# A change to a kernel

A Trainium2 kernel in Tile. Each change is traced through the code before it is run; then its result is given, and at the end why.

## The inputs

From the reference program:

~~~python
D_MODEL = 2048
BATCH = 1
SEQ = 256
DEPTH = 2
N_MIXERS = 2
N_MLA_LAYERS = (DEPTH + 1) // 2
N_SSM_LAYERS = DEPTH // 2
D_FF = 4 * D_MODEL
RMS_EPS = 1e-6
MLA_HEADS = 16
QK_NOPE_DIM = 128
QK_ROPE_DIM = 64
QK_HEAD_DIM = QK_NOPE_DIM + QK_ROPE_DIM
V_HEAD_DIM = 128
Q_LORA_RANK = 512
KV_LORA_RANK = 512
MLA_IN_DIM = Q_LORA_RANK + KV_LORA_RANK + QK_ROPE_DIM
ROPE_THETA = 10000.0
Q_BLOCK = 128
SSM_EXPAND = 2
SSM_D_INNER = SSM_EXPAND * D_MODEL
SSM_HEAD_DIM = 64
SSM_HEADS = SSM_D_INNER // SSM_HEAD_DIM
SSM_GROUPS = 8
SSM_HEADS_PER_GROUP = SSM_HEADS // SSM_GROUPS
SSM_STATE = 128
SSM_CONV_WIDTH = 4
SSM_CHUNK = 256
SSM_CONV_DIM = SSM_D_INNER + 2 * SSM_GROUPS * SSM_STATE
SSM_IN_DIM = SSM_D_INNER + SSM_CONV_DIM + SSM_HEADS
kernel_name = "hybrid_mla_mamba2_sqrelu_trunk"
~~~

The reference program's inputs, by name, type and shape:

~~~text
x: float32 [1, 256, 2048]
positions: int32 [1, 256]
mix_norm_g: float32 [2, 2048]
mlp_norm_g: float32 [2, 2048]
mlp_w_in: float32 [2, 2048, 8192]
mlp_w_out: float32 [2, 8192, 2048]
mla_w_in: float32 [1, 2048, 1088]
mla_q_norm_g: float32 [1, 512]
mla_w_uq: float32 [1, 512, 3072]
mla_kv_norm_g: float32 [1, 512]
mla_w_ukv: float32 [1, 512, 4096]
mla_qk_norm_q: float32 [1, 192]
mla_qk_norm_k: float32 [1, 192]
mla_w_o: float32 [1, 2048, 2048]
ssm_w_in: float32 [1, 2048, 10304]
ssm_conv_w: float32 [1, 4, 6144]
ssm_conv_b: float32 [1, 6144]
ssm_dt_bias: float32 [1, 64]
ssm_a_log: float32 [1, 64]
ssm_d: float32 [1, 64]
ssm_norm_g: float32 [1, 4096]
ssm_w_out: float32 [1, 4096, 2048]
~~~

## The kernel

This version passes the check below. Parts that the changes do not touch are left out, as marked.

~~~python
import math
from contextlib import ExitStack
import numpy as np
import concourse.bacc as bacc
import concourse.bass as bass
import concourse.tile as tile
from concourse import bass_utils, mybir
F32 = mybir.dt.float32
F32R = mybir.dt.float32r
I32 = mybir.dt.int32
AF = mybir.ActivationFunctionType
ALU = mybir.AluOpType
AX = mybir.AxisListType
PSUM = bass.MemoryType.PSUM
P = 128
S = 256
# ... lines 17 to 22 left out
GROUPS = 8
SCALE = HD ** -0.5
# ... lines 25 to 28 left out
def inv_two_pi_parts():
# ... lines 30 to 32 left out
    for _ in range(5):
# ... lines 34 to 36 left out
        parts.append(float(part))
# ... lines 38 to 45 left out
class Flow:
# ... lines 47 to 63 left out
    def halves(self, raw, n, step=None):
# ... lines 65 to 67 left out
        for o in range(0, n, step or n):
            v = slice(o, o + (step or n))
            self.last = nc.scalar.activation(h[:, v], raw[:, v], AF.Copy)
            nc.vector.tensor_tensor(lo[:, v], raw[:, v], h[:, v].bitcast(F32), ALU.subtract)
        return h, lo
    def narrow_halves(self, raw):
        nc = self.nc
        out = []
        for q, p in enumerate(("wh", "wl")):
# ... lines 77 to 79 left out
            nc.scalar.activation(v[:, :, 0], w, AF.Copy)
            nc.vector.tensor_tensor(v[:, :, 1], w, v[:, :, 0].bitcast(F32), ALU.subtract)
            out.append(t)
# ... lines 83 to 88 left out
    def next(self, key):
# ... lines 90 to 94 left out
        return u, self.split.pop(j)
# ... lines 96 to 106 left out
def classical(key, src, nk=4, n=512):
    def units(flow):
# ... lines 109 to 112 left out
        for k in range(0, nk, 2):
            ld = Load("raw", src[:, k * n:(k + 2) * n])
            first = key == ("ain", "q", 0)
            out.append(Unit(key, 2, n, [ld], lambda ld=ld, f=first: flow.halves(ld.tile, 2 * n, 512 if f else None)))
# ... lines 117 to 130 left out
        add = lambda out, a, b: nc.vector.tensor_tensor(st[out].tile, st[a].tile, st[b].tile, ALU.add)
# ... lines 132 to 156 left out
class Trunk:
    def __init__(self, tc, ctx, d, out):
        self.tc, self.nc, self.d, self.out = tc, tc.nc, d, out
        nc = self.nc
        pool = lambda name, bufs, **kw: ctx.enter_context(tc.tile_pool(name=name, bufs=bufs, **kw))
# ... lines 162 to 175 left out
    def name(self, s):
        self.uid += 1
        return f"{s}_{self.uid}"
    def later(self, n, fn):
        self.queue.append([n, fn])
# ... lines 181 to 208 left out
    def rsqrt(self, ssq, n, width, eps=EPS, scale=None):
# ... lines 210 to 214 left out
    def square_sum(self, src, acc, scale=1.0):
        n = src.shape[-1]
        junk = self.scratch()
        self.nc.scalar.activation(junk[:, :n], src, AF.Square, scale=scale, accum_out=acc)
    def split_out(self, h, lo, src):
        self.nc.scalar.activation(h, src, AF.Copy)
        self.nc.vector.tensor_tensor(lo, src, h.bitcast(F32), ALU.subtract)
    def transposes(self, src, h, lo, t, wide=True):
        sl = slice(t * P, (t + 1) * P)
# ... lines 224 to 229 left out
    def block(self, keys, lhs, n=512, accs=None, first=True, last=True):
        nc = self.nc
        if accs is None:
            accs = [self.acc_tile() for _ in range(2)]
# ... lines 234 to 266 left out
    def from_tiles(self, tiles, off=0):
        def lhs(kt, t):
            h, lo = tiles[(kt + off) // 4]
            sl = slice(t * P, (t + 1) * P)
# ... lines 271 to 281 left out
    def finalize(self, nb, accs, wide=True):
# ... lines 283 to 286 left out
        elif nb % 2 == 0:
            for t in range(2):
                self.nx[nb // 2, t] = [self.ktile(self.xtp).rearrange("p a b -> p (a b)").rearrange("p (k n) -> p k n", n=P)
                                       for _ in range(2)]
        for t in range(2):
# ... lines 292 to 296 left out
            nc.vector.tensor_tensor(x, accs[t], x, ALU.add)
            xg = self.scratch()
            nc.vector.tensor_tensor(xg, x, g, ALU.mult)
            self.square_sum(x, self.nx_ssq[:, t * 4 + nb:t * 4 + nb + 1])
            self.later(0, lambda h=h, lo=lo, xg=xg: self.transposed(xg, h, lo, wide))
    def boundary_end(self):
        self.xT = self.nx
        self.set_rstd(self.nx_ssq)
    def set_rstd(self, ssq):
        tot = self.stat(2)
        self.nc.vector.tensor_reduce(tot, ssq.rearrange("p (t n) -> p t n", t=2), AX.X, ALU.add)
        r = self.rsqrt(tot, 2, D)
        keep = self.rs_pool[self.phase % 2]
        self.phase += 1
        self.nc.gpsimd.tensor_copy(keep[:, 0:2], r)
        self.nc.gpsimd.tensor_scalar(keep[:, 2:4], r, 0.5, None, ALU.mult)
        self.rs = [keep[:, t:t + 1] for t in range(2)]
        self.rsh = [keep[:, 2 + t:3 + t] for t in range(2)]
    def add_residual(self, nb, accs):
        for t in range(2):
            x = self.x[t][nb]
            self.nc.vector.tensor_tensor(x, accs[t], x, ALU.add)
    def start(self, seq):
        nc, d = self.nc, self.d
        self.flow = Flow(nc, self.wp, seq, (6, 3))
        cst = self.c.tile([P, C_END], F32, name="cst")
        self.cst = cst
        self.ident = cst[:, C_ID:C_ID + P]
        self.mhalf = self.c.tile([P, 16], F32, name="mhalf")
        warm = self.s2.tile([P, 512], F32R, tag="s2", name="warm")
        nc.vector.memset(warm.bitcast(F32), 1.0)
        bank = self.sm.tile([P, 512], F32, tag="sm", name="warmed")
        for _ in range(WARM):
            nc.tensor.matmul(bank, warm[:, :P], warm, start=True, stop=True)
        nc.gpsimd.memset(self.mhalf, -0.5)
        nc.scalar.dma_start(cst[:, C_G0:C_GQ], d["cst"][:, C_G0:C_GQ])
        nc.scalar.activation(self.stat(1), self.mhalf[:, :1], AF.Copy)
        raws = [self.ktile(self.k4, F32) for _ in range(4)]
        parts = [(0, slice(k, k + 1)) for k in range(4)] + [(1, slice(0, 2)), (1, slice(2, 4)), (2, slice(0, 4)), (3, slice(0, 4))]
        def some_x():
            j, k = parts.pop(0)
            nc.sync.dma_start(raws[j][:, k], d["xT"][j][:, k])
        self.flow.load(2, ((0, 512), (512, 1024)), some_x)
        for u in range(3, 7):
            some_x()
            self.flow.load(u)
        self.pos = self.c.tile([P, 2], I32, name="pos")
        self.x = [[self.res.tile([P, 512], F32, name=f"x{t}{n}") for n in range(4)] for t in range(2)]
        self.rs_pool = [self.c.tile([P, 4], F32, name=f"rs{i}") for i in range(2)]
        self.phase = 0
        self.xT = [(self.ktile(self.xtp), self.ktile(self.xtp)) for _ in range(4)]
        def split_x(j, ks):
            h, lo = self.xT[j]
            for k in ks:
                g = cst[:, C_G0 + 4 * j + k:C_G0 + 4 * j + k + 1]
                if (j, k) == (0, 0):
                    nc.vector.tensor_scalar(h[:, k], raws[j][:, k], g, None, ALU.mult)
                else:
                    nc.scalar.activation(h[:, k], raws[j][:, k], AF.Copy, scale=g)
                nc.vector.scalar_tensor_tensor(lo[:, k], raws[j][:, k], g, h[:, k].bitcast(F32), ALU.mult, ALU.subtract)
        split_x(0, (0,))
        self.flow.convert(1)
        split_x(0, (1, 2))
        self.flow.convert(2)
        split_x(0, (3,))
        self.flow.load(7)
        nc.sync.dma_start(cst[:, :C_G0], d["cst"][:, :C_G0])
        nc.sync.dma_start(cst[:, C_GQ:], d["cst"][:, C_GQ:])
        nc.sync.dma_start(self.pos, d["pos"])
        split_x(1, range(4))
        ssq = self.stat(8)
        self.later(0, lambda: split_x(2, range(4)))
        self.later(1, lambda: split_x(3, range(4)))
        def stats(n):
            for t in range(2):
                nc.sync.dma_start(self.x[t][n], d["x"][t * P:(t + 1) * P, n * 512:(n + 1) * 512])
                self.square_sum(self.x[t][n], ssq[:, t * 4 + n:t * 4 + n + 1])
            if n == 3:
                self.set_rstd(ssq)
        for n, at in enumerate(X_AT):
# ... lines 377 to 383 stand in the diff
            self.mlp_body(mp, layer, gain)
    def combinations(self, mp, xa):
        nc = self.nc
        f, S = {}, {}
        def whole(i, t):
            pool = "rx" if len(f) < 3 else "ry"
            f[i, t] = self.flow.pools[pool].tile([P, 1024], F32, tag=pool, name=self.name("xf"))
            h, lo = (v.rearrange("p k n -> p (k n)").bitcast(F32) for v in xa[i, t])
            nc.vector.tensor_tensor(f[i, t], h, lo, ALU.add)
            return f[i, t]
        def put(name, src, pool):
            S[name] = [(self.ktile(self.xtp).rearrange("p a b -> p (a b)") if pool is None else
                        pool.tile([P, 1024], F32R, name=self.name("s" + name))).rearrange("p (k n) -> p k n", n=P)
                       for _ in range(2)]
            self.split_out(*[v.rearrange("p k n -> p (k n)") for v in S[name]], src)
        def less(out, a, b):
            nc.vector.tensor_tensor(out, a, b, ALU.subtract)
            return out
        def one():
            a21, a11 = whole(0, 1), whole(0, 0)
            a22 = whole(1, 1)
            less(a22, a21, a22)
            put("N5", a22, mp)
            f["s1"] = a22
        def two():
            put("N7", less(f[0, 1], f[0, 1], f[0, 0]), mp)
            put("N6", less(f[0, 0], f[0, 0], f["s1"]), mp)
            a12 = whole(1, 0)
            less(a12, a12, f[0, 0])
        def three():
            put("N3", f[1, 0], None)
        return S, (one, two, three)
    def mlp_body(self, mp, layer, gain):
        nc = self.nc
        xa, rs = self.xT, self.rs
        us = {}
        def hidden(r, pp, j, t):
            nc.scalar.activation(r, r, AF.Square)
            if (pp, j) not in us:
                us[pp, j] = (self.ktile(self.k4), self.ktile(self.k4))
            h, lo = us[pp, j]
            return lambda wide: self.transposes(r, h, lo, t, wide)
        def relu(src, t):
            r = self.scratch()
            nc.scalar.activation(r, src, AF.Relu, scale=rs[t])
            return r
        def lhs_x(kt, t):
            return [v[:, kt % 8] for v in xa[kt // 8, t]]
        def lhs_u(pp):
            return self.from_tiles([us[pp, 0], us[pp, 1]])
        S, steps = self.combinations(mp, xa)
        S["M1"], S["N4"], S["M2"] = xa[0, 0], xa[1, 1], xa[1, 0]
        out, bank, v, count = {}, {}, {}, {}
        due = []
        at = [0.0, 0.0]
        def when(us, fn):
            due.append((at[0] + us, fn))
        def move(us):
            at[0] += us
            for e in [e for e in due if e[0] <= at[0]]:
                due.remove(e)
                e[1]()
        def turn(r, p, j, t, us):
            fn = hidden(r, p, j, t)
            at[1] = max(at[0] + us, at[1] + TR_GAP)
            due.append((at[1], lambda: fn(False)))
        def pair_of_banks(pool):
            return [pool.tile([P, 512], F32, tag=pool.name, name=self.name(pool.name)) for _ in range(2)]
        def products(accs, key, lhs, kt, first, last):
            u, (h, lo) = self.flow.next(key)
            for q in range(2):
                k = 2 * kt + q
                wh, wl = h[:, q * 512:(q + 1) * 512], lo[:, q * 512:(q + 1) * 512]
                for t, b in enumerate(accs):
                    ah, al = lhs(k, t)
                    nc.tensor.matmul(b, ah, wh, start=first and q == 0, stop=False)
                    nc.tensor.matmul(b, ah, wl, start=False, stop=False)
                    nc.tensor.matmul(b, al, wh, start=False, stop=last and q == 1)
        sub = lambda o, a, b: nc.vector.tensor_tensor(o, a, b, ALU.subtract)
        plus = lambda o, a, b: nc.vector.tensor_tensor(o, a, b, ALU.add)
        def relu_in_place(r, t):
            nc.scalar.activation(r, r, AF.Relu, scale=rs[t])
            return r
        def after(name, p):
            if name == "M1":
                v["m1"] = self.scratch()
                nc.scalar.activation(v["m1"], bank["M1"], AF.Copy)
            elif name in ("N5", "N6"):
# ... lines 472 to 474 left out
                w, c, e = (self.scratch() for _ in range(3))
# ... lines 476 to 494 left out
        for tok in tokens:
            key = (tok[0], layer) + tok[1:]
            if tok[0] == "s":
                _, p, name, d = tok
# ... lines 499 to 505 left out
                products([bank[name]], key, lambda k, t: [x[:, k] for x in S[name]], d,
# ... lines 507 to 510 left out
            elif tok[0] == "c":
                _, p, j, o = tok
# ... lines 513 to 523 left out
            else:
                _, p, nb, o = tok
# ... lines 526 to 528 left out
                if o == 3:
                    self.add_residual(nb, out.pop(nb))
# ... lines 531 to 535 left out
        for nb in range(4):
            keys = [("mo", layer, 7, nb, q) for q in range(2)]
            if gain is None and nb == 3:
                self.last_block(keys, lhs_u(7))
                break
# ... lines 541 to 543 left out
            else:
                for t in range(2):
                    self.result(t, nb, slice(0, 512), accs[t])
# ... lines 547 to 552 left out
    def last_block(self, keys, lhs):
        units = [(wh, wl) for key in keys for nk, wh, wl, end in self.flow.piece(key)]
        for t, cols in ((0, slice(0, 512)), (1, slice(0, 256)), (1, slice(256, 512))):
# ... lines 556 to 563 left out
    def rope_tables(self, mp):
        nc = self.nc
        self.cc = mp.tile([P, 4, 64], F32, name="cc")
        self.ss = mp.tile([P, 4, 64], F32, name="ss")
        posf = self.stat(2)
        nc.vector.tensor_copy(posf, self.pos)
        ang = mp.tile([P, 2, 2, 32], F32, name="ang")
        inv = self.cst[:, C_INV:C_INV + 32]
        raw = mp.tile([P, 2, 32], F32, name="angr")
        for t in range(2):
            nc.vector.tensor_scalar(raw[:, t], inv, posf[:, t:t + 1], None, ALU.mult)
        hi = mp.tile([P, 2, 32], F32R, name="angh")
        nc.vector.tensor_copy(hi, raw)
        nc.vector.tensor_copy(ang[:, 0], hi.bitcast(F32))
        nc.vector.tensor_tensor(ang[:, 1], raw, hi.bitcast(F32), ALU.subtract)
        a2 = ang.rearrange("p a t f -> p (a t f)")
        tot = mp.tile([P, 128], F32, name="angs")
        pr = mp.tile([P, 128], F32, name="angp")
        rd = mp.tile([P, 128], F32, name="angq")
        def fraction(v, c=MAGIC):
            nc.vector.tensor_scalar(rd, v, c, c, ALU.add, ALU.subtract)
            nc.vector.tensor_tensor(v, v, rd, ALU.subtract)
# ... lines 586 to 598 left out
        nc.vector.tensor_scalar(rd[:, 0:64], f, MAGIC, MAGIC, ALU.add, ALU.subtract)
        nc.vector.tensor_tensor(f, f, rd[:, 0:64], ALU.subtract)
        nc.vector.tensor_scalar(f, f, 0.4999999, -0.4999999, ALU.min, ALU.max)
        self.later(3, lambda: self.rope_trig(mp, f, pr))
    def rope_trig(self, mp, f, pr):
# ... lines 604 to 606 left out
        with self.tc.issue_after(self.flow.last.ins):
            nc.scalar.activation(sn, f, AF.Sin, scale=2 * math.pi)
            nc.scalar.activation(cs, f, AF.Sin, scale=math.pi)
# ... lines 610 to 620 left out
    def rope(self, mp, x):
# ... lines 622 to 624 left out
        a = mp.tile([P, 4, 64], F32, tag="ropea", name=self.name("ra"), bufs=1).rearrange("p (t h) f -> p t h f", t=2)[:, :, 0:m]
        b = mp.tile([P, 4, 64], F32, tag="ropeb", name=self.name("rb"), bufs=1).rearrange("p (t h) f -> p t h f", t=2)[:, :, 0:m]
# ... lines 627 to 630 left out
    def latent(self, accs, gain, tiles):
        nc = self.nc
        ssq = self.stat(2)
        for t in range(2):
            self.square_sum(accs[t], ssq[:, t:t + 1], scale=self.rs[t])
# ... lines 636 to 640 left out
        for t in range(2):
            cn = self.scratch()
            nc.vector.scalar_tensor_tensor(cn, accs[t], r2[:, t:t + 1], g, ALU.mult, ALU.mult)
            fns.append(lambda t=t, cn=cn: self.transposes(cn, tiles[0], tiles[1], t))
        return fns
    def mla(self, gain):
        nc, d = self.nc, self.d
        with ExitStack() as ctx:
            mp = ctx.enter_context(self.tc.tile_pool(name="mla", bufs=1, reuse_waits="tile"))
            self.mla_body(mp, gain)
    def mla_body(self, mp, gain):
        nc, d = self.nc, self.d
        cq = [mp.tile([P, 4, 256], F32R, name=f"cq{i}") for i in range(2)]
        ckv = [mp.tile([P, 4, 256], F32R, name=f"ckv{i}") for i in range(2)]
        ir = mp.tile([P, P], F32R, name="ir")
        mr = mp.tile([P, P], F32R, name="mr")
        def setup():
            nc.scalar.activation(ir, self.ident, AF.Copy)
            nc.scalar.activation(mr, self.cst[:, C_MQ:C_MQ + P], AF.Copy)
            self.rope_tables(mp)
# ... lines 661 to 665 left out
        kro = mp.tile([P, 2, 64], F32, name="kro")
        krss = mp.tile([P, 4], F32, name="krss")
        kraw = mp.tile([P, 2, 64], F32, name="kraw")
# ... lines 669 to 677 left out
        self.rope(mp, kro.unsqueeze(2))
# ... lines 679 to 681 left out
        oT = [(self.ktile(self.k4), self.ktile(self.k4)) for _ in range(4)]
        U = [dict() for _ in range(UNITS)]
# ... lines 684 to 692 left out
        def q_norm(u):
            accs, r = U[u]["q"], U[u]["qr"]
            qn = mp.tile([P, 2, 2 * HD], F32, tag="qn", name=f"qn{u}", bufs=2)
# ... lines 696 to 701 left out
            self.rope(mp, qn[:, :, 256:384].rearrange("p t (h f) -> p t h f", h=2))
            U[u]["qn"] = qn
        def s0kv(u):
            accs = self.block([("ukv", u)], ckvT)
            v = mp.tile([P, 2, 2, P], F32, tag="v", name=f"v{u}", bufs=3)
# ... lines 707 to 711 left out
            for t in range(2):
                nc.scalar.activation(v[:, t].rearrange("p h f -> p (h f)"), accs[t][:, 256:512], AF.Copy)
            U[u]["kv"], U[u]["kr"], U[u]["v"] = accs, self.rsqrt(tot, 4, HD), v
        def k_norm(u):
            accs, r = U[u]["kv"], U[u]["kr"]
            kn = mp.tile([P, 2, 2 * HD], F32, tag="kn", name=f"kn{u}", bufs=2)
            for t in range(2):
                for h in range(2):
# ... lines 720 to 722 left out
                    nc.scalar.activation(kn[:, t, 256 + h * 64:320 + h * 64], kro[:, t], AF.Copy, scale=rc)
            U[u]["kn"] = kn
        def s1(u, name):
# ... lines 726 to 730 left out
            for i in range(2):
# ... lines 732 to 739 left out
                if i and name == "q":
                    for h in range(2):
                        r = slice(64 * h, 64 * h + 64)
                        nc.scalar.activation(dst[r, 2 + h], b[r, 0:256], AF.Copy)
                elif (i == 0) == (name == "q"):
                    nc.vector.tensor_copy(dst[:, 2 * i:2 * i + parts], v)
                else:
                    nc.scalar.activation(dst[:, 2 * i:2 * i + parts], v, AF.Copy)
            U[u][name + "T"] = dst
        def s2(u):
# ... lines 750 to 753 left out
            for h in range(2):
# ... lines 755 to 765 left out
                for i, (a, z) in enumerate(spans):
                    j = 2 * h + i
                    nc.scalar.activation(p[:, h * 384 + a:h * 384 + z], b[:, a:z], AF.Exp, bias=nm[:, j:j + 1],
                                         scale=SCALE, accum_out=sm[:, j:j + 1])
# ... lines 770 to 775 left out
        def s3(u):
            p = U[u]["p"]
            pT = self.ktile(self.xtp, F32).rearrange("p a b -> p (a b)")
            for h in range(2):
                b = self.bank()
                for i in range(3):
                    nc.tensor.transpose(b[:, i * P:(i + 1) * P], p[:, h * 384 + i * P:h * 384 + (i + 1) * P], self.ident)
                if h == 0:
                    nc.vector.tensor_copy(pT[:, 0:384], b[:, 0:384])
                else:
                    nc.scalar.activation(pT[:, 384:768], b[:, 0:384], AF.Copy)
            U[u]["pT"] = pT
        def s4(u):
            pT, v = U[u]["pT"], U[u]["v"]
            b = self.bank()
            for h in range(2):
                o = h * 256
                nc.tensor.matmul(b[:, o:o + 256], v[:, 0, h], pT[:, h * 384:h * 384 + 256], start=True, stop=False)
                nc.tensor.matmul(b[:, o + P:o + 256], v[:, 1, h], pT[:, h * 384 + 256:h * 384 + 384], start=False, stop=True)
            h, lo = oT[u // 2]
            k = (u % 2) * 2
            self.split_out(h[:, k:k + 2], lo[:, k:k + 2], b.rearrange("p (k n) -> p k n", k=2))
            U[u].clear()
        lhs = self.from_tiles(oT)
        wo = lambda nb, qs: [("wo", q, nb) for q in qs]
        def wob(nb, q, accs=None):
            return self.block(wo(nb, [q]), self.from_tiles(oT, 4 * q), accs=accs, first=q == 0, last=q == 3)
        s0q(0)
        s0q(1)
        q_stats(0)
        q_stats(1)
        for fn in lat:
            fn()
        q_norm(0)
        q_norm(1)
        for u in range(UNITS):
            if 0 < u and u + 1 < UNITS:
                s0q(u + 1)
                q_stats(u + 1)
            if u == UNITS - 1:
                a0 = wob(0, 0)
            if u >= 2:
                s3(u - 2)
            if u >= 1:
                s1(u - 1, "k")
            if 0 < u and u + 1 < UNITS:
                q_norm(u + 1)
            s0kv(u)
            if u >= 2:
                s4(u - 2)
            if u >= 1:
                s2(u - 1)
            s1(u, "q")
            k_norm(u)
        self.boundary_begin(gain, True)
        a1 = wob(1, 0)
        s1(UNITS - 1, "k")
        s3(UNITS - 2)
        wob(0, 1, a0)
        s4(UNITS - 2)
        s2(UNITS - 1)
        wob(1, 1, a1)
        s3(UNITS - 1)
        wob(0, 2, a0)
        s4(UNITS - 1)
        wob(1, 2, a1)
        wob(0, 3, a0)
        self.finalize(0, a0)
        wob(1, 3, a1)
        self.finalize(1, a1)
        for nb in (2, 3):
            self.finalize(nb, self.block(wo(nb, range(4)), lhs))
        self.boundary_end()
    def ssm(self, gain):
        with ExitStack() as ctx:
            sp = ctx.enter_context(self.tc.tile_pool(name="ssm", bufs=1, reuse_waits="tile"))
            dp = ctx.enter_context(self.tc.tile_pool(name="cum", bufs=1, space=bass.MemoryType.DRAM))
            self.ssm_body(sp, dp, gain)
    def ssm_body(self, sp, dp, gain):
        nc, d, cst = self.nc, self.d, self.cst
        xT = self.from_tiles(self.xT)
        rs, rsh = self.rs, self.rsh
        rs2 = self.rs_pool[(self.phase - 1) % 2][:, 0:2]
        tri = sp.tile([P, 256], F32, name="tri")
        aneg = sp.tile([P, 64], F32, name="aneg")
# ... lines 861 to 870 stand in the diff
        far = [None] * GROUPS
        def setup():
            nc.vector.tensor_copy(tri[:, 0:P], cst[:, C_TRI:C_TRI + P])
            nc.gpsimd.memset(tri[:, P:256], 1.0)
            nc.scalar.activation(aneg, cst[:, C_ALOG:C_ALOG + 64], AF.Exp)
        self.later(0, setup)
        def conv(ev, ct, dst, lag, after):
            def half(j):
                b = self.bank(early[0])
                for k in range(2):
                    for t in range(2):
                        o = k * 256 + t * P
                        nc.tensor.transpose(b[:, o:o + P], ev[t][:, (2 * j + k) * P:(2 * j + k + 1) * P], self.ident)
                a = self.scratch()
                for k in range(2):
                    c = ct + 2 * j + k
                    wc = lambda i: cst[:, C_CW + 4 * c + i:C_CW + 4 * c + i + 1]
                    s, o = b[:, k * 256:(k + 1) * 256], a[:, k * 256:(k + 1) * 256]
                    nc.scalar.activation(o, s, AF.Identity, bias=cst[:, C_CB + c:C_CB + c + 1], scale=wc(3))
                    for i in (2, 1, 0):
                        m = 3 - i
                        nc.vector.scalar_tensor_tensor(o[:, m:256], s[:, 0:256 - m], wc(i), o[:, m:256], ALU.mult, ALU.add)
                th = self.scratch()
                nc.scalar.activation(th, a, AF.Tanh, scale=0.5)
                nc.vector.scalar_tensor_tensor(dst(j), th, 1.0, a, ALU.add, ALU.mult)
            self.later(lag, lambda: half(0))
            self.later(lag + 1, lambda: half(1))
            if after:
                self.later(lag + 5, after)
        def evac(accs):
            ev = []
            for t in range(2):
                e = self.scratch()
                nc.scalar.activation(e, accs[t], AF.Copy, scale=rs[t])
                ev.append(e)
            return ev
        def bc_block(name, i):
            accs = self.block([("si", name, i, q) for q in range(4)], xT)
            t = self.ktile(self.k4, F32)
            fm[name, i] = t
            conv(evac(accs), (32 if name == "B" else 40) + 4 * i,
                 lambda j: t[:, 2 * j:2 * j + 2].rearrange("p a b -> p (a b)"), 0, None)
        def dt_block():
            self.narrow_block(("si", "dt", 0, 0), self.xT, dt_chain)
        def dt_chain(b):
            v, e, s, z, q = (sp.tile([P, 2, 64], F32, name=f"dt{i}") for i in range(5))
            for t in range(2):
                nc.vector.scalar_tensor_tensor(v[:, t], b[:, t * 64:(t + 1) * 64], rs[t], cst[:, C_DTB:C_DTB + 64],
                                               ALU.mult, ALU.add)
            nc.scalar.activation(e, v, AF.Abs)
            nc.scalar.activation(e, e, AF.Exp, scale=-1.0)
            nc.vector.tensor_scalar(s, e, 2.0, None, ALU.add)
            nc.vector.reciprocal(s, s)
            nc.vector.tensor_tensor(s, s, e, ALU.mult)
            nc.vector.tensor_tensor(z, s, s, ALU.mult)
            nc.vector.tensor_scalar(q, z, 1.0 / 17, None, ALU.mult)
            for c in (15, 13, 11, 9, 7, 5, 3):
                nc.vector.scalar_tensor_tensor(q, q, 1.0 / c, z, ALU.add, ALU.mult)
            nc.vector.scalar_tensor_tensor(q, q, 1.0, s, ALU.add, ALU.mult)
            nc.vector.tensor_scalar(v, v, 0.0, None, ALU.max)
            nc.vector.scalar_tensor_tensor(dt, q, 2.0, v, ALU.mult, ALU.add)
            la = sp.tile([P, 2, 64], F32, name="la")
            for t in range(2):
                nc.vector.scalar_tensor_tensor(la[:, t], dt[:, t], -1.0, aneg, ALU.mult, ALU.mult)
            cum = sp.tile([64, S], F32, name="cum")
            def cums():
                b = self.bank(False)
# ... lines 938 to 944 stand in the diff
                for t in range(2):
                    nc.tensor.transpose(b[:, t * 64:(t + 1) * 64], cum[:, t * P:(t + 1) * P], self.ident[:64, :64])
                nc.tensor.matmul(b[:, 128:192], tri[:, P:256], la[:, 0], start=True, stop=True)
                nc.vector.tensor_scalar(ncum.rearrange("p t h -> p (t h)"), b[:, 0:128], -1.0, None, ALU.mult)
                for t in range(2):
                    nc.vector.tensor_tensor(edge[:, t], b[:, 128:192], ncum[:, t], ALU.add)
                nc.scalar.activation(edge[:, 0], edge[:, 0], AF.Exp)
                nc.scalar.activation(edge[:, 1], edge[:, 1], AF.Exp, scale=-1.0)
                nc.vector.tensor_tensor(edge[:, 0], edge[:, 0], dt[:, 0], ALU.mult)
                nc.vector.tensor_scalar(edge[:, 1], edge[:, 1], 2.0, None, ALU.mult)
            self.later(2, cums)
        def cb_group(g):
            B, C = fm["B", g // 4][:, g % 4], fm["C", g // 4][:, g % 4]
# ... lines 958 to 967 stand in the diff
            ev = evac(accs)
            fmx = [None, None]
            def dst(j):
# ... lines 971 to 977 stand in the diff
                        o = (k % 2) * 256 + t * P
                        nc.tensor.transpose(b[:, k * P:(k + 1) * P], fmx[k // 2][:, o:o + P], self.ident)
# ... lines 980 to 1026 stand in the diff
                        if t:
                            nc.gpsimd.tensor_tensor(x, x, far[g], ALU.add)
                        nc.vector.scalar_tensor_tensor(x, x, 0.5, y[t], ALU.mult, ALU.add)
                    ready.add(g)
            self.later(1, product)
        yT = [None] * GROUPS
        def z_block(g):
            accs = self.block([("si", "z", g, q) for q in range(4)], xT)
            ng = self.gain_tile(d["sng"][g])
            ssq = self.stat(2)
            ws = []
            for t in range(2):
                w = self.scratch()
                nc.scalar.activation(w, accs[t], AF.Tanh, scale=rsh[t])
                nc.vector.scalar_tensor_tensor(w, w, 1.0, accs[t], ALU.add, ALU.mult)
                ws.append(w)
            yT[g] = (self.ktile(self.k4), self.ktile(self.k4))
            def gate():
                if g not in ready:
                    self.later(0, gate)
                    return
                for t in range(2):
                    x = xg[g][t]
                    nc.gpsimd.tensor_tensor(x, ws[t], x, ALU.mult)
                    self.square_sum(x, ssq[:, t:t + 1], scale=rs[t])
                rr = self.rsqrt(ssq, 2, 512, 4 * EPS)
                r = self.stat(2)
                nc.vector.tensor_tensor(r, rr, rs2, ALU.mult)
                for t in range(2):
                    nc.vector.scalar_tensor_tensor(ws[t], xg[g][t], r[:, t:t + 1], ng, ALU.mult, ALU.mult)
                    self.later(0, lambda t=t: self.transposes(ws[t], yT[g][0], yT[g][1], t, False))
                self.later(0, lambda: gated.add(g))
            self.later(1, gate)
        def o_block(i, nb):
            assert 2 * i in gated and 2 * i + 1 in gated
            return self.block([("so", 2 * i + q, nb) for q in range(2)], self.from_tiles(yT[2 * i:2 * i + 2]))
        bc_block("B", 0)
        dt_block()
        bc_block("B", 1)
        bc_block("C", 0)
        bc_block("C", 1)
        for g in range(GROUPS):
            self.later(2 + g % 2 + 4 * (g // 2), lambda g=g: cb_group(g))
        self.pump = pump
        for step in SSM_ORDER:
            kind, i = step[0], int(step[1])
            if step == "x2":
                early[0] = False
            if kind == "x":
                x_block(i)
            elif kind == "z":
                z_block(i)
            elif i < 3:
                for nb in range(4) if len(step) == 2 else ((0, 1) if step[2] == "a" else (2, 3)):
                    self.add_residual(nb, o_block(i, nb))
            else:
                self.boundary_begin(gain, True)
                for pair in ((0, 1), (2, 3)):
                    accs = {}
                    for nb in pair:
                        accs[nb] = self.block([("so", 6, nb)], self.from_tiles(yT[6:8]), last=False)
                    for nb in pair:
                        self.block([("so", 7, nb)], self.from_tiles(yT[7:8]), accs=accs[nb], first=False)
# ... lines 1090 to 1096 stand in the diff
WARM = 7
LATE5 = ()
TR = (10, 8, 7, 7, 5)
TR_GAP = 4
PAUSE = 2.7
def merged(p, blocks):
    main = [(n, d) for d in range(4) for n in ("M1", "N7", "N5", "N6") if n != "N5" or d not in LATE5]
    late = [(n, d) for d in range(4) for n in ("N5", "N4") if n == "N4" or d in LATE5]
    second = [(n, d) for d in range(4) for n in ("M2",)] + [("N3", d) for d in range(4)]
    units = [(b, o) for b, n in blocks for o in range(n)]
    vector = {"M1": 1.22, "N4": 1.22, "M2": 1.22, "N3": 1.22}
    pe = 28 * 1.36 + 2.72 * len(units) + 16 * 0.11
    ve = (40 - len(LATE5)) * 1.22 + 1.22 * len(units) + 1.37 * len(blocks) + 11 * 0.68
    t = work = 0.0
    rest, done, out = -9.0, {}, []
    def ready(n, d):
        if n in ("N4", "N5"):
            return t >= done.get(("N6", d), 1e9) + 12 or (n, d) in main
        if n == "M2":
            return t >= done.get(("M1", 3), 1e9) + 7
        if n == "N3":
            return t >= max(done.get((q, 3), 1e9) for q in ("N5", "N6")) + 7
        return True
    while main or late or second or units:
        op = next((q for q in (late, main, second) if q and ready(*q[0])), None)
        filler = t >= rest and len(units) > (4 if p == 7 and op else 0)
        if filler and (op is None or work > t * ve / pe - 2):
            b, o = units.pop(0)
            out.append(b + (o,))
            t, work = t + 2.72, work + 1.22
            if not units or units[0][0] != b:
                rest, work = t + (PAUSE if b[0] == "o" else 10), work + 1.37
        else:
            if op is None:
                op = late or second
            n, d = op.pop(0)
            out.append(("s", p, n, d))
            t, work = t + 1.36, work + (1.22 if n == "N5" and d in LATE5 else vector.get(n, 2.44))
            done[n, d] = t
            if n in ("N5", "N6") and d == 3 and {("N5", 3), ("N6", 3)} <= set(done):
                work += 2.73
            elif d == 3 and n in ("N4", "M2", "N3"):
                work += 0.68
    return out
def plan():
    out = [("c", 0, 0, o) for o in range(8)]
    for p in range(1, 8):
        first = [(("o", p - 2, 3), 4)] if p > 1 else [(("c", 0, 1), 8)]
        out += merged(p, first + [(("o", p - 1, nb), 4) for nb in range(4 if p == 7 else 3)])
    return out
def sequence(d):
    seq = []
    add = lambda *a: seq.append(classical(*a))
    for q in range(4):
        add(("ain", "q", q), d["ain"][q, 0])
    add(("ain", "r", 0), d["ainr"], 16, 64)
    for q in range(4):
        add(("ain", "c", q), d["ain"][q, 1])
    uq = lambda u: add(("uq", u), d["uq"][u], 4, 384)
    ukv = lambda u: add(("ukv", u), d["ukv"][u])
    wo = lambda nb, qs: [add(("wo", q, nb), d["wo"][q, nb]) for q in qs]
    uq(0)
    uq(1)
    for u in range(UNITS):
        if 0 < u and u + 1 < UNITS:
            uq(u + 1)
        if u == UNITS - 1:
            wo(0, (0,))
        ukv(u)
    wo(1, (0,))
    for q in range(1, 4):
        wo(0, (q,)), wo(1, (q,))
    wo(2, range(4)), wo(3, range(4))
    def mlp(i):
        mi, mo = d[f"mi{i}"], d[f"mo{i}"]
        unit = [seven(i, p, mi) for p in range(8)]
        for tok in plan():
            if tok[0] == "s":
                seq.append(lambda flow, t=tok: [unit[t[1]](flow, *t[2:])])
            else:
                kind, p, j, o = tok
                src = mi[o // 2, 2 * p + j] if kind == "c" else mo[2 * p + o // 2, j]
                seq.append(part((kind, i) + tok[1:], src[:, (o % 2) * 1024:(o % 2) * 1024 + 1024]))
# ... lines 1180 to 1182 left out
    mlp(0)
# ... lines 1184 to 1201 left out
    mlp(1)
    return seq
def trunk(tc, d, out):
    with ExitStack() as ctx:
        ctx.enter_context(tc.manual_schedule(engines={mybir.EngineType.PE}))
        k = Trunk(tc, ctx, d, out)
        k.start(sequence(d))
        k.mla(d["g"][0])
        k.mlp(0, d["g"][1])
        k.ssm(d["g"][2])
        k.mlp(1, None)
# ... lines 1213 to 1220 left out
def kernel(x, positions, mix_norm_g, mlp_norm_g, mlp_w_in, mlp_w_out,
# ... lines 1222 to 1226 left out
    x = f(x).reshape(S, D)
    a = {}
    a["x"] = np.ascontiguousarray(x)
    a["xT"] = np.ascontiguousarray(x.T.reshape(4, 4, P, S).transpose(0, 2, 1, 3))
# ... lines 1231 to 1256 left out
        np.eye(P, dtype=np.float32), f(mix_norm_g)[0].reshape(16, P).T, rep(f(mla_qk_norm_q)[0]), rep(f(mla_qk_norm_k)[0]),
# ... lines 1258 to 1262 left out
    out = nc.dram_tensor("out", (S, D), F32, kind="ExternalOutput").ap()
# ... lines 1264 to 1266 left out
    return res.results[0]["out"].reshape(1, S, D)
~~~

## The check

Each version is built for the chip and then run in the instruction-level simulator with its race detector on. The run must end, and the outputs must be finite and agree with the reference within bounds. A version can fail by a data race, a semaphore race, a deadlock, NaN or inf, wrong values, a read of memory that it has not written, or a refusal by the build. The simulator fills memory that was never written with NaN and refuses most reads of bytes that still belong to an earlier tile. Tile gives a tile its slot at its first write; tiles of one tag take their slots in the order in which the code first writes them, while other ready work may be reordered; a deadlock over slots is found when the kernel is built.

## Change 1, to the kernel above

~~~diff
--- before.py
+++ after.py
@@ -377,7 +377,7 @@
             self.later(at, lambda n=n: stats(n))
     def mlp(self, layer, gain):
         with ExitStack() as ctx:
-            mp = ctx.enter_context(self.tc.tile_pool(name="mlp", bufs=1, reuse_waits="tile")); mp.tile([P, 3200], F32, name="pad")
+            mp = ctx.enter_context(self.tc.tile_pool(name="mlp", bufs=1, reuse_waits="tile"))
             for name, n in (("rx", 4), ("ry", 1)):
                 self.flow.pools[name] = ctx.enter_context(self.tc.tile_pool(name=name, bufs=n, reuse_waits="tile"))
             self.flow.ahead = (4, 3)
@@ -861,10 +861,10 @@
         dt = sp.tile([P, 2, 64], F32, name="dt")
         ncum = sp.tile([P, 2, 64], F32, name="ncum")
         edge = sp.tile([P, 2, 64], F32, name="edge")
-        cumD = dp.tile([64, S], F32, name="cumD")
+        cumD = dp.tile([32, 2 * S], F32, name="cumD")
         cb = [None] * GROUPS
         fm = {}
-        xg = [None] * GROUPS
+        xg, xd = [None] * GROUPS, [None] * GROUPS
         yps = {}
         early = [True]
         hq, ready, gated = [], set(), set()
@@ -938,7 +938,7 @@
                 nc.tensor.matmul(b[:64, 0:256], la[:, 0], tri, start=True, stop=False)
                 nc.tensor.matmul(b[:64, P:256], la[:, 1], tri[:, 0:P], start=False, stop=True)
                 nc.scalar.activation(cum, b[:64, 0:256], AF.Copy)
-                nc.scalar.dma_start(cumD, cum)
+                nc.scalar.dma_start(cumD.rearrange("a (b s) -> (a b) s", b=2), cum)
                 self.later(0, back)
             def back():
                 b = self.bank(False)
@@ -958,10 +958,10 @@
             b = self.bank(early[0])
             nc.tensor.matmul(b[:, 0:256], B[:, 0:P], C, start=True, stop=True)
             nc.tensor.matmul(b[:, 256:384], B[:, P:256], C[:, P:256], start=True, stop=True)
-            t = sp.tile([P, 384], F32, name=f"cb{g}")
-            for o in (0, 256):
-                nc.vector.scalar_tensor_tensor(t[:, o:o + P], b[:, o:o + P], 0.125, tri[:, 0:P], ALU.mult, ALU.mult)
-            nc.scalar.activation(t[:, P:256], b[:, P:256], AF.Copy, scale=0.125)
+            t = sp.tile([P, 3, P], F32, name=f"cb{g}")
+            for i in range(2):
+                nc.vector.scalar_tensor_tensor(t[:, i], b[:, 2 * i * P:2 * i * P + P], 0.125, tri[:, 0:P], ALU.mult, ALU.mult)
+            nc.scalar.activation(t[:, 2], b[:, P:256], AF.Copy, scale=0.125)
             cb[g] = t
         def x_block(g):
             accs = self.block([("si", "x", g, q) for q in range(4)], xT)
@@ -971,7 +971,9 @@
                 fmx[j] = self.scratch()
                 return fmx[j]
             def back():
-                xg[g] = []
+                xg[g], xd[g] = [], []
+                heads_of = lambda v: v.rearrange("p (h f) -> p h f", h=8)
+                spread = lambda v: v[:, 8 * g:8 * g + 8].unsqueeze(2).to_broadcast([P, 8, 64])
                 for t in range(2):
                     b = self.bank(False)
                     for k in range(4):
@@ -980,47 +982,45 @@
                     x = sp.tile([P, 512], F32, tag="xtm", name=f"xtm{g}_{t}", bufs=6)
                     nc.scalar.activation(x, b, AF.Copy)
                     xg[g].append(x)
+                    w = sp.tile([P, 512], F32, tag="xd", name=f"xd{g}_{t}", bufs=4)
+                    nc.vector.tensor_tensor(heads_of(w), heads_of(b), spread(dt[:, t]), ALU.mult)
+                    xd[g].append(w)
                 dg = self.gain_tile(d["dsk"][g])
-                for i in range(8):
+                for i in range(0, 8, 2):
                     hq.append((g, i, dg))
-                heads_of = lambda v: v.rearrange("p (h f) -> p h f", h=8)
-                spread = lambda v: v[:, 8 * g:8 * g + 8].unsqueeze(2).to_broadcast([P, 8, 64])
                 xw = self.scratch()
                 nc.gpsimd.tensor_tensor(heads_of(xw), heads_of(xg[g][0]), spread(edge[:, 0]), ALU.mult)
                 def across():
                     b = self.bank(False)
-                    nc.tensor.matmul(b, cb[g][:, P:256], xw, start=True, stop=True)
+                    nc.tensor.matmul(b, cb[g][:, 2], xw, start=True, stop=True)
                     far[g] = sp.tile([P, 512], F32, tag="far", name=f"far{g}", bufs=2)
                     nc.vector.tensor_tensor(heads_of(far[g]), heads_of(b), spread(edge[:, 1]), ALU.mult)
                 self.later(1, across)
             conv(ev, 4 * g, dst, 0, back)
+        turns = [0]
         def pump():
-            for _ in range(2 if len(hq) > HEAD_BACKLOG else 1):
-                if hq:
-                    g, i, dg = hq.pop(0)
-                    head(g, i, dg)
-                    if i == 7:
-                        break
+            turns[0] += 1
+            if hq and (len(hq) > HEAD_BACKLOG or turns[0] % 2):
+                head(*hq.pop(0))
         def head(g, i, dg):
             h = 8 * g + i
-            cm = sp.tile([P, S], F32, tag="cm", name=f"cm{h}", bufs=4)
-            nc.sync.dma_start(cm, cumD[h:h + 1].to_broadcast([P, S]))
-            m = sp.tile([P, 256], F32, tag="mt", name=f"mt{h}", bufs=6)
-            half = lambda t: m[:, t * P:(t + 1) * P]
-            for t in range(2):
-                nc.vector.tensor_scalar(half(t), cm[:, t * P:(t + 1) * P], ncum[:, t, h:h + 1], 0.0, ALU.add, ALU.min)
-            nc.scalar.activation(m, m, AF.Exp)
-            for t in range(2):
-                nc.vector.scalar_tensor_tensor(half(t), half(t), dt[:, t, h:h + 1], cb[g][:, 256 * t:256 * t + P],
-                                               ALU.mult, ALU.mult)
+            m = sp.tile([P, 2, 2, P], F32, tag="cm", name=f"cm{h}", bufs=4)
+            nc.sync.dma_start(m.rearrange("p a t n -> p (a t n)"), cumD[h // 2:h // 2 + 1].to_broadcast([P, 2 * S]))
+            for k in range(2):
+                for t in range(2):
+                    nc.scalar.activation(m[:, k, t], m[:, k, t], AF.Exp, bias=ncum[:, t, h + k:h + k + 1])
+            v = m.rearrange("p a t n -> p a (t n)")
+            scores = cb[g][:, 0:2].rearrange("p t n -> p (t n)").unsqueeze(1).to_broadcast([P, 2, 2 * P])
+            nc.vector.scalar_tensor_tensor(v, v, 1.0, scores, ALU.min, ALU.mult)
             def product():
                 if i == 0:
                     yps[g] = [self.yp.tile([P, 512], F32, tag="yp", name=f"y{g}_{t}") for t in range(2)]
                 y = yps[g]
-                o = slice(i * 64, (i + 1) * 64)
-                for t in range(2):
-                    nc.tensor.matmul(y[t][:, o], half(t), xg[g][t][:, o], start=True, stop=True)
-                if i == 7:
+                for k in range(2):
+                    o = slice((i + k) * 64, (i + k + 1) * 64)
+                    for t in range(2):
+                        nc.tensor.matmul(y[t][:, o], m[:, k, t], xd[g][t][:, o], start=True, stop=True)
+                if i == 6:
                     for t in range(2):
                         x = xg[g][t]
                         nc.gpsimd.tensor_tensor(x, x, dg, ALU.mult)
@@ -1090,7 +1090,7 @@
                         self.finalize(nb, accs[nb], False)
                 self.boundary_end()
 X_AT = (1, 2, 3, 3)
-HEAD_BACKLOG = 4
+HEAD_BACKLOG = 2
 SSM_ORDER = ["x0", "x1", "x2", "z0", "x3", "z1", "x4", "z2", "o0", "x5", "z3", "x6", "z4", "o1",
              "x7", "z5", "z6", "o2a", "z7", "o2b", "o3"]
 B12 = "raw"
~~~

### Trace

1. The hunks in order.
- `mlp`: the never-written `pad` tile [P, 3200] leaves pool `mlp`.
- `cumD` (DRAM) goes from [64, 256] to [32, 512]; list `xd` is added.
- `cums`: the DMA writes `cumD` through the view `"a (b s) -> (a b) s"`.
- `cb_group`: `cb` becomes [P, 3, P]: two masked diagonal blocks at 0 and 1, the cross block at 2.
- `back`: new tag `xd` (bufs 4), PSUM bank `b` times `dt` on VectorE; `hq` gets 4 entries per group.
- `across` reads `cb[g][:, 2]`.
- `pump` issues one head pair on odd turns, or under backlog.
- `head`: tag `cm` is [P, 2, 2, P]; tag `mt` goes; Exp takes `bias=ncum`, the clamp moves after Exp; `product` reads `xd`, ends at `i == 6`.
- `HEAD_BACKLOG` 4 to 2.

2. Space. `pad` removal frees at most 12,800 bytes per partition in `mlp`. In `ssm`: old `cm` 4 × 1024 plus `mt` 6 × 1024 is 10,240 bytes; new `cm` 4 × 2048 plus `xd` 4 × 2048 is 16,384 bytes. Growth is 6 KiB; `cb` stays at 1536 bytes each. The other pools stand in lines left out, so no total can be formed.

3. `cumD` layout. View row `2a + b` is `cumD[a, 256b : 256b+256]`, contiguous, all 64 rows written by one DMA. `head` has `h = 8g + i`, i in 0, 2, 4, 6, so h is even: h = 0 reads row 0 (heads 0, 1), h = 30 row 15, h = 62 row 31 (heads 62, 63). Then `m[p, k, t, n] = cum[h+k, 128t + n]`. In range, and the DRAM tile is tracked by Tile from write to read.

4. `cb`. i = 0 reads `b[:, 0:128]`, i = 1 reads `b[:, 256:384]`, the same columns as `o` = 0 and 256 before; `t[:, 2]` takes `b[:, 128:256]`, which `across` now reads. `cb[g][:, 0:2]` flattened is 256 contiguous elements, matching `(t n)` in `v`. One PSUM input each. Indices agree.

5. `xd`. `nc.vector.tensor_tensor(heads_of(w), heads_of(b), spread(dt[:, t]), ALU.mult)` has one PSUM input, one SBUF input with a zero step, on VectorE: legal. ScalarE's `activation(x, b, AF.Copy)` reads the same bank; Tile serialises two engines on one bank within a tensor. `dt` is written in `dt_chain`, reached from `dt_block()` before any `x_block`. Partitions of `b` are source tokens of half t, as are those of `dt[:, t]`, so moving `dt` from the stationary matrix to `xd` gives the same sum over s.

6. Slots of `xd`. Two tiles per group, 4 slots: `xd{g+2}` needs the products of group g done. If those are issued on PE after instructions that depend on the blocked VectorE write, the build finds a cycle. Group g puts 4 entries in `hq`; two go at once under backlog above 2, the rest every other turn, about 6 turns. `SSM_ORDER` puts x0, x1, x2 back to back. How often `pump` runs per block is in lines left out, so this is open and not decided by printed lines.

7. Removed break at `i == 7`. `yps[g]` is allocated at `i == 0` in `product`; one `head` per `pump` keeps the end of one group and the start of the next in different turns, which the break did before. `far[g]` is read at `i == 6`: `across` is queued with `later(1, ...)` in `back`, while the fourth pair pops at least four turns later. Closed.

8. The clamp. Old: `tensor_scalar(half(t), cm[...], ncum[:, t, h:h + 1], 0.0, ALU.add, ALU.min)`, then Exp, so the argument was at most 0. New: `activation(m[:, k, t], m[:, k, t], AF.Exp, bias=ncum[:, t, h + k:h + k + 1])` with no clamp. Partition p is token s = 128t + p, column n is token l = 128t + n; the argument is `cum[l] - cum[s]`. `la = -dt * aneg` with `aneg = Exp(A_log)` positive and `dt` a softplus, so `cum` falls with the token. For l ≥ s the argument is at most 0. For l < s it is positive: the sum of `dt * A` over s − l tokens, up to 127 of them (p = 127, n = 0).

9. Does it overflow? fp32 Exp exceeds its range above about 88.7. That needs a mean `dt * A` above 88.7 / 127 ≈ 0.70 in one of 64 heads and either half. `setup_inputs` is not printed. With the usual Mamba2 draw, A up to 16 and a bias giving dt up to 0.1, `dt * A` reaches 1.6 before the projection term, which raises the mean of the softplus further; sums of 100 to 200 in some head are then likely. With A_log and the bias near zero, dt is about 0.7 and A about 1, a sum near 89 or above. Both common draws reach inf in `m`.

10. A count to resolve: `activation(edge[:, 1], edge[:, 1], AF.Exp, scale=-1.0)` in the passing code is unclamped. Its input is `b[:, 128:192] + ncum[:, 1]`, the first-half total minus `cum[l]` for l in the second half, which is positive; scale −1 makes it negative. `edge[:, 0]` is total minus `cum[s]`, negative. So the passing code never exponentiates a positive sum, and gives no evidence that such sums are small.

11. What follows the inf. `scalar_tensor_tensor(v, v, 1.0, scores, ALU.min, ALU.mult)` gives min(inf, 1) = 1, times `scores`, which is zero where `tri` masks l < s. The result is 0, not NaN. On the diagonal the argument is `cum − cum`: both come from the same `cum` tile, by DMA and by transpose, so it is 0 or clamped to 1. The final output is therefore finite and equal to the old one up to rounding. The inf, though, is written to SBUF by the Exp and read as an input by the VectorE instruction, so it exists on the way. The Trainium skill, ScalarE: Activation LUTs, states that out-of-range inputs are clamped per function and +Inf maps to +Inf; whether the high saturation of Exp gives inf or the largest float, the Trainium skill does not say.

12. Ordering in `head`. The DMA writes `m`, four in-place Exps follow, then VectorE, then 4 matmuls into `y[t][:, o]`, each `start=True, stop=True` on disjoint columns: i = 0 covers 0:128, i = 6 covers 384:512. No accumulation, so cleared bits do no harm. `cm` has 4 slots, each freed by its `product` two turns later.

13. Weighing. Layouts, indices and operands close in steps 3 to 5, 7 and 12. Space (step 2) and the `xd` slots (step 6) are possible build failures resting on unseen lines. The unclamped Exp of step 8 is independent of schedule and, on likely inputs, writes inf into `m`, which the check counts as inf on the way even though `ALU.min` removes it next. A pass needs either small decay sums or an inf that goes uncounted. The forecast is inf at the Exp in `head`.

Verdict before the run: it produces NaN or inf (chance of passing: 42 in 100).

### Result

The version produced NaN or inf.

~~~text
NonfiniteError: dt.float32@cm0_10135_set:[[512, 128], [1, 128]]_acted has 4222 nonfinite elements, 25.76904296875%
~~~

## Trying a fix

Step 8 found it: the message's 4222 nonfinite elements are 25.77% of 16384, one [128, 128] block of `cm0`, row step 512, as the unclamped Exp in `head` writes it. A repair can bound `cum[l] - cum[s]` at 0 before Exp; the later `ALU.min` acts too late.

~~~diff
--- before.py
+++ after.py
@@ -1009,5 +1009,7 @@
             for k in range(2):
                 for t in range(2):
-                    nc.scalar.activation(m[:, k, t], m[:, k, t], AF.Exp, bias=ncum[:, t, h + k:h + k + 1])
+                    nc.vector.tensor_scalar(m[:, k, t], m[:, k, t], ncum[:, t, h + k:h + k + 1], 0.0, ALU.add, ALU.min)
+            flat = m.rearrange("p a t n -> p (a t n)")
+            nc.scalar.activation(flat, flat, AF.Exp)
             v = m.rearrange("p a t n -> p a (t n)")
             scores = cb[g][:, 0:2].rearrange("p t n -> p (t n)").unsqueeze(1).to_broadcast([P, 2, 2 * P])
~~~

Four `tensor_scalar` calls add `ncum` and clamp at 0 in place, so the single Exp over 512 elements sees nothing positive and yields at most about 1. No tile or slot is added, and the pair layout, `xd` and `cumD` stay. The run got as far as `cm0`, so the build likely passed; changed scheduling, or a fault in `product` that the stop at `cm0` hid, is the remaining risk. Both look small. Chance of passing: 88 in 100.

The patched version passed the check.

The run confirms that bounding the argument before Exp removes the nonfinite values, and that nothing behind them fails; it does not test a chip, where the patched version was not run. The patch keeps the infinities from arising, but by the code `ALU.min` and the zeros in `scores` already kept them out of the final values, so what it mends is what the check refuses, not a wrong output. It gives up the subtraction fused into Exp as `bias`: four VectorE calls return, as before the change. `ALU.min` with 1.0 is now almost redundant. The printed `edge` Exps need no mending.

## Why change 1 failed

The rule comes from the message: a nonfinite activation result stops the run, whatever follows. Before the change, `ALU.add, ALU.min` with 0.0 ahead of Exp protected these lines. Likely only the checker objects: by the code, `ALU.min` with 1.0 turns inf into 1 and `tri` has zeroed `scores` there. The Trainium skill, ScalarE: Activation LUTs, says that out-of-range inputs are clamped and that Exp of +Inf is +Inf; whether a chip stores a large finite value or inf here, `ALU.min` with 1.0 bounds it before it meets `scores`.

The trace in hindsight. Step 8 decided it and holds; step 11 saw that the inf is stored before `ALU.min`. Step 9 guessed at inputs that are not printed; the message settles it, with overflow already in `cm0`. 4222 entries match token gaps of about 37 and more, so roughly 2.4 per token if uniform, well over the 0.70 needed. Step 13's doubt whether a passing inf counts is settled: it does. Steps 2 and 6 rested on left-out lines; the patched version keeps the same `cm` and `xd` tiles and passed, so neither space nor slots was a fault.

To carry over. When a change moves a clamp or mask from before an Exp to after it, bound the argument over the whole tile, masked entries included, or show that it stays below about 88.7, above which Exp overflows fp32; a difference of cumulative decays is positive on the masked side.
